# A change to a kernel

A Trainium2 kernel in raw Bass. Each change is traced through the code before it is run; then its result is given, and at the end why.

## The inputs

From the reference program:

~~~python
D_MODEL = 1024
BATCH = 1
SEQ = 256
DEPTH = 2
CONV_WIDTH = 512
CONV_K = 3
SSM_WIDTH = 512
SSM_GROUP = 16
SSM_GROUPS = SSM_WIDTH // SSM_GROUP
SSM_STATE = 64
DT_MIN = 0.001
DT_MAX = 0.1
ATTN_HEADS = 8
HEAD_DIM = 64
ATTN_WIDTH = ATTN_HEADS * HEAD_DIM
IDX_HEADS = 4
IDX_DIM = 64
TOPK_MAX = 256
Q_BLOCK = 128
ROPE_THETA = 10000.0
N_BRANCH = 3
D_FF_DENSE = 2816
N_EXPERTS = 8
TOP_K_EXPERTS = 2
D_FF_EXPERT = 3584
N_DENSE_LAYERS = (DEPTH + 1) // 2
N_MOE_LAYERS = DEPTH // 2
EPS = 1e-6
IN_SIZES = (CONV_WIDTH, CONV_WIDTH, CONV_WIDTH, SSM_WIDTH, ATTN_WIDTH, HEAD_DIM, HEAD_DIM,
            IDX_HEADS * IDX_DIM, IDX_DIM, IDX_HEADS, N_BRANCH * D_MODEL)
IN_COLS = sum(IN_SIZES)
kernel_name = "hybrid_conv_s5_dsa_moe_block"
~~~

## The kernel

This version passes the check below. Parts that the changes do not touch are left out, as marked.

~~~python
from contextlib import ExitStack
import numpy as np
import concourse.bass as bass
from concourse import mybir
ALU = mybir.AluOpType
ACT = mybir.ActivationFunctionType
F32 = mybir.dt.float32
F32R = mybir.dt.float32r
I32 = mybir.dt.int32
AX_X = mybir.AxisListType.X
P = 128
D = 1024
SEQ = 256
BLOCKS = SEQ // P
DEPTH = 2
KD = D // P
# ... lines 17 to 26 left out
FF_DENSE = 2816
EXPERTS = 8
FF_EXPERT = 3584
EPS = 1e-6
SLOTS = 96
ROUNDS = -(-SEQ // SLOTS)
TILE = 32
TILES = SLOTS // TILE
NEG = -1e30
DEAD = -3e38
HALF = 512
WIDE = HALF * TILES // 4
# ... lines 39 to 42 left out
DENSE_W = 256
DENSE_STRIPES = FF_DENSE // DENSE_W
MOE_STRIPES = FF_EXPERT // HALF
MIX_CHUNKS = 35
DENSE_CHUNKS = 3 * DENSE_STRIPES
MOE_CHUNKS = 6 * MOE_STRIPES
# ... lines 49 to 71 left out
def mixer_stream(w_in, w_out_a, w_out_b, w_out_c, w_glu, w_o, layer):
    wi = w_in[layer].rearrange("(k p) n -> p k n", p=P)
    stripe = lambda col, width: [(wi[:, 4 * h:4 * h + 4, col:col + width], (4, width)) for h in range(2)]
# ... lines 75 to 87 left out
    def step(self, ins):
        ins.then_inc(self.sem, 1)
        self.n += 1
# ... lines 91 to 95 left out
def trunk(nc, x, gains, w_in, par, w_glu, w_out_a, w_out_b, w_out_c, w_o, rope, slot_ids, ffn_w1, ffn_w3, ffn_w2,
          router_w, moe_w1, moe_w3, moe_w2, table_store, out):
    with ExitStack() as ctx:
# ... lines 99 to 102 left out
        ps = ctx.enter_context(nc.psum_tensor("ps", [P, 8, HALF], F32))
# ... lines 104 to 172 left out
        hidT = sb("hidT", [P, 3 * HALF], F32, ffn)[:, 0:WIDE]
        xgT_all = sb("xgT", [P, 2 * KD, P], F32, ffn)
        xgT = xgT_all[:, 0:KD, 0:SLOTS]
        y_hi = sb("y_hi", [P, D], F32R, ffn)[0:SLOTS]
        y_lo = sb("y_lo", [P, D], F32R, ffn)[0:SLOTS]
# ... lines 178 to 183 left out
        pick = sb("pick", [P, BLOCKS, P], F32, ffn)[:, :, 0:SLOTS]
        pickT = sb("pickT", [P, BLOCKS, P], F32R, ffn)[0:SLOTS]
        xg_tok = sb("xg_tok", [P, D], F32, ffn)[0:SLOTS]
        rt = sb("rt", [P, 10, BLOCKS, EXPERTS], F32, ffn)
        rt8 = sb("rt8", [P, BLOCKS, 8], F32, ffn)
# ... lines 189 to 195 left out
        y_sb = sb("y_sb", [P, D], F32, ffn)[0:SLOTS]
# ... lines 197 to 202 left out
        last_hidT = xgT_all[:, KD:2 * KD, :].rearrange("p k n -> p (k n)")[:, 0:WIDE]
        raw_full = [sem(f"raw_full{i}") for i in range(RAW)]
        hi_done, lo_done, used = sem("hi_done"), sem("lo_done"), sem("used")
        dve_step, pool_step = sem("dve_step"), sem("pool_step")
        names = """gain_loaded0 gain_loaded1 gain_loaded2 gain_loaded3 x_loaded0 x_loaded1 consts zero_made upper_made rope_loaded par_loaded0 par_loaded1 rates_loaded
# ... lines 208 to 215 left out
            table_loaded0 table_loaded1 bu_ps
            transfer_done folded bT_ps bT_copied aT_ps aT_copied arow_ps ba_done k0_ps k0_copied pads_zero
            scanned rotated y_ps skip_done gelu_done yg_hi_done yg_lo_done glu_sig yb_made yb_hi_done yb_lo_done
# ... lines 219 to 225 stand in the diff
        y_rows = nc.dram_tensor("y_rows", ((EXPERTS - 1) * SLOTS, D), F32, kind="Internal").ap()
        h_rows = table_store.rearrange("j (p two) n -> (j p) (two n)", two=2)[0:SEQ, :]
        block = ctx.enter_context(nc.Block())
        streams = [mixer_stream(w_in, w_out_a, w_out_b, w_out_c, w_glu, w_o, layer) for layer in range(DEPTH)]
        ACC_FIRST = 1 + 2 * BLOCKS + 4
        def acc_before(rnd, e):
# ... lines 232 to 237 stand in the diff
            return t.rearrange("p (k n) -> p k n", k=4)
        def slot_view(buf, n, shape):
            k, w = shape
            return buf[:, n % (RAW if buf is raw else SPLIT), 0:k * w].rearrange("p (k n) -> p k n", k=k)
        def split_hi(act, n, turns=0, width=CHUNK):
            act.wait_ge(raw_full[n % RAW], 16 * (n // RAW + 1) + 16 * turns)
            if n >= NATIVE + SPLIT - 1:
                act.wait_ge(used, n - SPLIT + 1 + 6 * turns)
            act.activation(w_hi[:, n % SPLIT, 0:width], raw[:, n % RAW, 0:width], ACT.Copy)\
               .then_inc(hi_done, NATIVE + 1 if n == NATIVE else 1)
        def split_lo(dve, n, seen=None, width=CHUNK):
            dve.wait_ge(hi_done, n + 1 if seen is None else seen)
# ... lines 250 to 252 left out
        def value(eng, v):
            return v if isinstance(v, int) else eng.snap(v)
# ... lines 255 to 269 left out
        def ops(eng, own):
            def tt(o, a, b, op):
                own.step(eng.tensor_tensor(o, a, b, op))
            def ts(o, a, c1, op1, c2=None, op2=None):
                own.step(eng.tensor_scalar(o, a, c1, c2, op1, op2) if op2 is not None else
# ... lines 275 to 354 left out
        def s5_powers(eng, own, first=0, last=7):
# ... lines 356 to 369 left out
            for level in range(first, last):
# ... lines 371 to 388 left out
                last = eng.tensor_tensor(dst[:, 1, n:2 * n, :], by_re[:, 1], by_im[:, 0], ALU.add)
# ... lines 390 to 468 left out
        def _(sp):
            for b in range(BLOCKS):
                sp.dma_start(x_tok[:, b, :], x[0][b * P:(b + 1) * P, :]).then_inc(S[f"x_loaded{b}"], 16)
            def load(n, src, dst):
                if n >= RAW:
                    sp.wait_ge(used if n - RAW < NATIVE else lo_done, n - RAW + 1)
# ... lines 475 to 506 left out
            def experts(rnd):
                n = MOE0 + rnd * EXPERTS * MOE_CHUNKS
                def up(m, turns, w, e, t):
                    col = value(sp, t * HALF)
                    for half in range(2):
                        row = value(sp, KD * e + 4 * half)
                        load_at(m + half, turns, w[:, bass.ds(row, 4), bass.ds(col, HALF)], used)
                def down(m, turns, e, t):
                    for half in range(2):
                        row = value(sp, K2 * e + 4 * t + 2 * half)
                        load_at(m + half, turns, w2e[:, bass.ds(row, 2), :], used)
                def expert(e, last):
                    with sp.Fori(1, MOE_STRIPES) as t:
                        turns = MOE_STRIPES * e + t - 1
                        up(n + 4, turns, w1e, e, t)
                        up(n + 6, turns, w3e, e, t)
                        down(n + 8, turns, e, t - 1)
                    turns = MOE_STRIPES * e + MOE_STRIPES - 1
                    if last:
                        down(n + 4, turns, e, MOE_STRIPES - 1)
                        return
                    up(n + 4, turns, w1e, e + 1, 0)
                    up(n + 6, turns, w3e, e + 1, 0)
                    down(n + 8, turns, e, MOE_STRIPES - 1)
# ... lines 531 to 541 left out
            with sp.If(most_tokens > SLOTS):
                for rnd in range(1, ROUNDS):
                    experts(rnd)
                sp.wait_ge(S["acc_done"], acc_before(ROUNDS, 0))
            for i in range(4):
                half, b = i // 2, i % 2
                cols = slice(half * HALF, (half + 1) * HALF)
                sp.wait_ge(S["acc_done"], acc_before(0, EXPERTS - 1) + i + 1)
# ... lines 550 to 553 left out
        def _(pe):
# ... lines 555 to 559 left out
            def whole_columns(n, bank, k0, width, first, last, blocks=range(BLOCKS)):
# ... lines 561 to 566 left out
                if BLOCKS - 1 in blocks:
                    mm.then_inc(used, 1)
            def whole_channels(n, bank, k0, first, last):
# ... lines 570 to 576 left out
                mm.then_inc(used, 1)
            def columns(n, bank, k0, nk, width, first, last, seen=None):
                pe.wait_ge(lo_done, n + 1 if seen is None else seen)
# ... lines 580 to 585 left out
                mm.then_inc(used, 1)
            def channels(n, bank, k0, x_hi, x_lo, first, last):
# ... lines 588 to 598 left out
                mm.then_inc(used, 1)
# ... lines 600 to 602 left out
            def columns_block(n, bank, k0, nk, width, b, ready):
# ... lines 604 to 614 left out
                if b == BLOCKS - 1:
                    mm.then_inc(used, 1)
# ... lines 617 to 629 left out
            def two_rows(n, xs, bank, parts, second_ready=None, between={}):
# ... lines 631 to 640 left out
                for h in range(2):
                    for i, (x_hi, x_lo, k0) in enumerate(xs):
# ... lines 643 to 647 left out
                        if h == 1:
                            mm.then_inc(used, 1)
                        elif i == 1:
                            mm.then_inc(parts, 1)
            def rows(n, k0, x_hi, x_lo, first, last, bank=0, blocks=BLOCKS, seen=None, block0=None,
                     gates_read=None, middle=None):
                pe.wait_ge(lo_done, n + 1 if seen is None else seen)
# ... lines 655 to 668 left out
                mm.then_inc(used, 1)
# ... lines 670 to 686 left out
            def out_quarters(n, k0, x_hi, x_lo, layer):
                pe.wait_ge(lo_done, n + 1)
                for b in range(BLOCKS):
                    tok = slice(b * P, b * P + P)
                    for h in range(2):
# ... lines 692 to 694 left out
                        if (b, h) == (1, 1):
                            mm.then_inc(used, 1)
# ... lines 697 to 829 left out
            def mixer(layer):
# ... lines 831 to 834 left out
                def stripe(c, bank, half, width=HALF):
                    if c0 + c + half < NATIVE:
                        whole_columns(c0 + c + half, bank, 4 * half, width, half == 0, half == 1)
                        return
                    columns(c0 + c + half, bank, 4 * half, 4, width, half == 0, half == 1)
# ... lines 840 to 939 left out
                def first_rows(b):
                    mm = first_rows_block(c0 + C_WO, b, 4 * layer + 2 * b + 1)
                    if b == BLOCKS - 1:
                        mm.then_inc(used, 1)
# ... lines 944 to 1008 left out
            def clear(bank, count):
                for b in range(bank, bank + count):
                    pe.matmul(ps[:, b, 0:P], zero_r[:, :], zero_r[:, :], start=True, stop=False,
                              skip_group_check=True)
            def dense():
                n0 = DENSE0
                def up(n, i, turns, parts=(0, 1)):
                    for which in parts:
                        bank, read = ((0, S["sil_done"]), (1, S["hid_done"]))[which]
                        if i is not None:
                            pe.wait_ge(read, i)
                        pe.wait_ge(lo_done, n + which + 1 + 6 * turns)
                        hi, lo = (slot_view(w, n + which, (KD, DENSE_W)) for w in (w_hi, w_lo))
                        for k in range(KD):
                            for c in range(DENSE_W // P):
                                dst = ps[:, bank, c * SEQ:(c + 1) * SEQ]
                                cols = slice(c * P, (c + 1) * P)
                                pe.matmul(dst, hi[:, k, cols], hT_hi[:, k, :], start=k == 0 and c == 0, stop=False,
                                          skip_group_check=True)
                                pe.matmul(dst, lo[:, k, cols], hT_hi[:, k, :], start=False, stop=False,
                                          skip_group_check=True)
                                mm = pe.matmul(dst, hi[:, k, cols], hT_lo[:, k, :], start=False, stop=k == KD - 1,
                                               skip_group_check=True)
                        mm.then_inc(used, 1)
# ... lines 1033 to 1035 left out
                def first_up():
                    hi, lo = (slot_view(w, n0, (KD, DENSE_W)) for w in (w_hi, w_lo))
                    tiles = [(c, ps[:, 0, c * SEQ:(c + 1) * SEQ], slice(c * P, (c + 1) * P))
                             for c in range(DENSE_W // P)]
                    pe.wait_ge(lo_done, n0 + 1)
# ... lines 1041 to 1053 left out
                    mm.then_inc(used, 1)
# ... lines 1055 to 1057 left out
                up(n0, None, 0, (1,))
                pe.wait_ge(S["zero_made"], 1)
                clear(4, 4)
                pairs = (DENSE_STRIPES - 1) // 2
                def stripe(t, h, spread=False):
                    m = n0 + 2 + 3 * h
                    i = 2 * t + 1 + h
                    up(m, i, t)
                    if spread:
                        spread_a(1)
                    pe.wait_ge(S["hidT_lo_done"], i)
                    rows(m + 2, 0, x_hi, x_lo, False, False, bank=4, seen=m + 3 + 6 * t)
                with pe.Fori(0, pairs - 1) as t:
                    stripe(t, 0)
                    stripe(t, 1)
                turn_a(1)
                stripe(pairs - 1, 0, spread=True)
                up(n0 + 5, DENSE_STRIPES - 1, pairs - 1)
                pe.wait_ge(S["hidT_lo_done"], DENSE_STRIPES - 1)
                two_rows(n0 + DENSE_CHUNKS - 2, ((x_hi, x_lo, 0), (last_hi, last_lo, 0)), 4, S["x_parts"],
                         DENSE_STRIPES)
# ... lines 1079 to 1109 left out
            def experts(rnd):
                n0 = MOE0 + rnd * EXPERTS * MOE_CHUNKS
                e0 = rnd * EXPERTS
                i0 = DENSE_STRIPES + e0 * MOE_STRIPES
                def loaded(m, turns):
                    pe.wait_ge(raw_full[m % RAW], 16 * (m // RAW + 1) + 16 * turns)
                def four_tiles(bank, x_of, w, first, last):
                    for g in range(TILES):
                        pe.matmul(ps[tile_rows(g), bank, 0:WIDE], x_of(g), w[:, 0:WIDE], start=first, stop=last,
                                  skip_group_check=True, tile_position=(0, TILE * g))
                    for g in range(TILES):
                        mm = pe.matmul(ps[SLOTS:P, bank, g * P:(g + 1) * P], x_of(g), w[:, WIDE:HALF],
                                       start=first and g == 0, stop=last, skip_group_check=True,
                                       tile_position=(0, SLOTS))
                    return mm
# ... lines 1125 to 1136 stand in the diff
                            mm = four_tiles(which, lambda g: xgT[:, kk, tile_rows(g)],
                                            slot_view(raw, m, (4, HALF))[:, k, :], kk == 0, kk == KD - 1)
                        mm.then_inc(used, 1)
                def turn_hidden(i):
                    pe.wait_ge(S["hid_done"], i + 1)
# ... lines 1142 to 1149 stand in the diff
                        for k in range(2):
# ... lines 1151 to 1157 stand in the diff
                def last_down(n, i, turns):
                    pe.wait_ge(S["hidT_copied"], i - DENSE_STRIPES)
                    for half in range(2):
                        for chunk in range(2):
                            m = n + chunk
                            if half == 0:
                                loaded(m, turns)
                            for k in range(2):
                                mm = four_tiles(2 + half, hidden_tile(last_hidT, 2 * chunk + k),
                                                slot_view(raw, m, (2, D))[:, k, half * HALF:(half + 1) * HALF],
                                                False, chunk == 1 and k == 1)
                            if half == 1:
                                mm.then_inc(used, 1)
# ... lines 1171 to 1177 stand in the diff
                        for b in range(BLOCKS):
                            mm = pe.matmul(ps[:, 6 + k // 4, (k % 4) * P:(k % 4) * P + SLOTS],
                                           h_all[:, b, k * P:k * P + P], pick[:, b, :],
                                           start=k % 4 == 0 and b == 0, stop=b == 1, skip_group_check=True)
                        if k % 4 == 3:
                            mm.then_inc(S["gather_ps"], 1)
                def find_tokens(e):
                    pe.wait_ge(S["tokens_made"], 1)
                    pe.wait_ge(S["pick_done"], BLOCKS * (e0 + e + 1))
                    for b in range(BLOCKS):
                        mm = pe.matmul(ps[0:SLOTS, 5, 0:1], pick[:, b, :], token_id[:, b:b + 1], start=b == 0,
                                       stop=b == 1, skip_group_check=True)
                    mm.then_inc(S["token_ps"], 1)
                def turn_gathered(e):
                    pe.wait_ge(S["xg_loaded"], 16 * (e0 + e))
                    for k in range(KD):
                        tr = pe.transpose(ps[:, 6 + k // 4, (k % 4) * P:(k % 4) * P + SLOTS],
                                          xg_tok[:, k * P:k * P + P], ident[0:SLOTS, 0:SLOTS])
# ... lines 1196 to 1201 stand in the diff
                def scatter(e, last):
                    scattered = scattered_before(rnd, e)
                    pe.wait_ge(S["pickT_done"], scattered + 1)
                    for half in range(2):
                        pe.wait_ge(S["y_lo_done"], 4 * scattered + 2 * half + 2)
                        for b in range(BLOCKS):
                            dst = ps[:, 2 + half if b == 0 else 6 + half, :]
                            pe.matmul(dst, pickT[:, b, :], y_hi[:, half * HALF:(half + 1) * HALF], start=True,
                                      stop=False, skip_group_check=True)
                            mm = pe.matmul(dst, pickT[:, b, :], y_lo[:, half * HALF:(half + 1) * HALF], start=False,
                                           stop=True, skip_group_check=True)
# ... lines 1213 to 1274 stand in the diff
            mixer(0)
            dense()
# ... lines 1277 to 1281 left out
            with pe.If(most_tokens > SLOTS):
# ... lines 1283 to 1285 left out
        def _(act):
# ... lines 1287 to 1318 left out
            def sigmoid_gate(layer, c, k, half):
                act.wait_ge(used, MIX0[layer] + c + 2)
                if k >= 4:
                    act.wait_ge(S["mixed_done"], 5 * layer + 1)
                elif k >= 2:
# ... lines 1324 to 1350 left out
            def yc_hi(layer):
                act.wait_ge(S["o_copied"], 4 * (layer + 1))
                act.wait_ge(used, MIX0[layer] + C_OA + 2)
# ... lines 1354 to 1369 left out
            def mixer(layer):
# ... lines 1371 to 1404 left out
                def copy_index():
                    act.wait_ge(used, c0 + C_KV + 2)
# ... lines 1407 to 1438 left out
                def square_queries():
                    act.wait_ge(used, c0 + C_Q + 2)
                    act.activation(squares[:, :, 0:HALF], ps[:, 2:4, :], ACT.Square).then_inc(S["sq_done"], 1)
                def copy_queries():
                    act.wait_ge(used, c0 + C_Q + 2)
# ... lines 1444 to 1447 left out
                def copy_su():
                    act.wait_ge(used, c0 + C_SU + 2)
                    act.activation(flat(su[:, :, :]), banks(0, 2), ACT.Copy).then_inc(S["su_copied"], 1)
                def copy_u():
                    act.wait_ge(used, c0 + C_AU + 2)
# ... lines 1453 to 1484 left out
                def sigmoid_glu():
                    act.wait_ge(used, c0 + C_GLU + 1)
# ... lines 1487 to 1575 left out
            def silu(i, after, width=HALF):
                act.wait_ge(used, after)
                act.wait_ge(S["hid_done"], i)
                act.activation(sil[:, 0:width], ps[:, 0, 0:width], ACT.Silu).then_inc(S["sil_done"], 1)
            def dense():
                n = DENSE0
                def made_hi(i, rows_used):
                    act.wait_ge(S["hid_done"], i + 1)
                    if rows_used is not None:
                        act.wait_ge(used, rows_used)
# ... lines 1586 to 1600 left out
                with act.Fori(0, (DENSE_STRIPES - 3) // 2) as t:
# ... lines 1602 to 1608 left out
                last = n + 5 + 6 * ((DENSE_STRIPES - 3) // 2)
                i = DENSE_STRIPES - 2
# ... lines 1611 to 1640 left out
            def experts(rnd):
                n0 = MOE0 + rnd * EXPERTS * MOE_CHUNKS
                e0 = rnd * EXPERTS
                i0 = DENSE_STRIPES + e0 * MOE_STRIPES
# ... lines 1645 to 1651 stand in the diff
                    act.wait_ge(S["rows_stored"], 16 * e + 16)
                    rows = y_sb[:, :].rearrange("s (h n) -> s h n", h=2)
                    act.activation(rows[:, :, 0:WIDE], ps[0:SLOTS, 2:4, 0:WIDE], ACT.Copy).then_inc(S["y_taken"], 1)
                    for g in range(TILES):
                        act.activation(rows[tile_rows(g), :, WIDE:HALF], ps[SLOTS:P, 2:4, g * P:(g + 1) * P],
                                       ACT.Copy).then_inc(S["y_taken"], 1)
                def y(e, half):
                    at = half * HALF
                    moved = value(act, 6 * scattered_before(rnd, e) + 3 * half + 3)
                    act.activation(y_hi[:, at:at + WIDE], ps[0:SLOTS, 2 + half, 0:WIDE], ACT.Copy)\
                       .then_inc(S["y_hi_done"], 1)
                    for g in range(TILES):
                        act.activation(y_sb[tile_rows(g), at + WIDE:at + HALF],
                                       ps[SLOTS:P, 2 + half, g * P:(g + 1) * P], ACT.Copy)\
                           .then_inc(S["y_moved"], 1)
                    act.wait_ge(S["y_moved"], moved)
                    act.activation(y_hi[:, at + WIDE:at + HALF], y_sb[:, at + WIDE:at + HALF], ACT.Copy)\
                       .then_inc(S["y_hi_done"], 1)
                def expert(e, last):
                    i = i0 + MOE_STRIPES * e
                    turns = MOE_STRIPES * e
                    up(i, 1, turns)
                    if last or rnd > 0:
                        act.wait_ge(S["pickT_ps"], scattered_before(rnd, e) + 1)
                        act.activation(flat(pickT[:, :, :]), ps[0:SLOTS, 5, 0:2 * P], ACT.Copy)\
                           .then_inc(S["pickT_done"], 1)
                    with act.Fori(2, MOE_STRIPES) as t:
# ... lines 1679 to 1684 stand in the diff
                        if rnd == 0:
                            rows_out(e)
                        else:
# ... lines 1688 to 1694 left out
                    act.wait_ge(used, n0 + 6 + 6 * (turns + t))
# ... lines 1696 to 1699 left out
                silu(i0, n0 + 2, WIDE)
                with act.Fori(0, EXPERTS - 1) as e:
                    expert(e, False)
                expert(EXPERTS - 1, True)
# ... lines 1704 to 1710 left out
            with act.If(most_tokens > SLOTS):
# ... lines 1712 to 1714 left out
        def _(dve):
            own = Chain(dve, dve_step)
            def add(i, b, half, bank, after=None):
                if (b, half) == (1, 1):
                    dve.wait_ge(used, after)
# ... lines 1720 to 1741 left out
            def enter(i, bank, after, gains, turned_bank):
# ... lines 1743 to 1747 left out
                add(i, 1, 1, bank, after)
# ... lines 1749 to 1805 left out
            def conv_output(layer):
                dve.wait_ge(used, MIX0[layer] + C_AB + 2)
# ... lines 1808 to 1876 left out
            def merge_gate(layer, branch, c):
                dve.wait_ge(S["gate_done"], 6 * layer + 2 * (branch + 1))
                for b in range(BLOCKS):
                    if b == 0:
                        dve.wait_ge(S["branch_block0"], 2 * layer + branch + 1)
                    else:
                        dve.wait_ge(used, MIX0[layer] + c + 2)
# ... lines 1884 to 1889 left out
            def merge_last(layer, q):
# ... lines 1891 to 1895 left out
                else:
                    dve.wait_ge(used, MIX0[layer] + C_OB + 2)
# ... lines 1898 to 1905 left out
            def mixer(layer):
# ... lines 1907 to 1945 left out
                def conv_input():
                    dve.wait_ge(used, c0 + C_AC + 2)
# ... lines 1948 to 2050 left out
            def times_up(sil_seen, w3_used, turned, width=HALF, lows=None):
                dve.wait_ge(S["sil_done"], sil_seen)
                dve.wait_ge(used, w3_used)
# ... lines 2054 to 2059 left out
            def dense():
# ... lines 2061 to 2076 left out
                with dve.Fori(0, (DENSE_STRIPES - 3) // 2) as t:
# ... lines 2078 to 2087 left out
                m = n + 7 + 6 * ((DENSE_STRIPES - 3) // 2)
                i = DENSE_STRIPES - 2
# ... lines 2090 to 2099 left out
            def route():
# ... lines 2101 to 2122 left out
                for b in range(BLOCKS):
                    own.step(dve.max(rt8[:, b, :], lg[:, b, :]))
                own.join()
                first, second = (rt8[:, :, k:k + 1].broadcast_to([P, BLOCKS, EXPERTS]) for k in range(2))
                own.step(dve.tensor_tensor(gt, lg, second, ALU.is_gt))
                own.step(dve.tensor_tensor(eq, lg, second, ALU.is_equal))
                own.step(dve.tensor_tensor(shifted_l, lg, first, ALU.subtract))
# ... lines 2130 to 2142 left out
                dve.memset(slot_of[:, :, :], -1.0).then_inc(S["acc_done"], 1)
                dve.wait_ge(S["acc_done"], 1)
# ... lines 2145 to 2148 left out
            def choice_gates():
# ... lines 2150 to 2157 left out
                dve.tensor_copy(most_i[:, :], most[0:1, :]).then_inc(S["most_done"], 1)
                own.step(dve.tensor_scalar(token_id[:, 0:1], ps[:, 2, 24:25], -1.0, None, ALU.add))
                dve.tensor_scalar(token_id[:, 1:2], ps[:, 2, 24:25], float(P - 1), None, ALU.add)\
# ... lines 2161 to 2167 stand in the diff
                    ids = slot_id[:, 0, 0:SLOTS]
                    if rnd == 0:
                        ins = dve.tensor_scalar(pick[:, b, :], ids, slot, None, ALU.is_equal)
                    else:
                        ins = dve.tensor_scalar(pick[:, b, :], ids, float(rnd * SLOTS), slot, ALU.add, ALU.is_equal)
                    ins.then_inc(S["pick_done"], 1)
            def experts(rnd):
                n0 = MOE0 + rnd * EXPERTS * MOE_CHUNKS
                e0 = rnd * EXPERTS
                i0 = DENSE_STRIPES + e0 * MOE_STRIPES
# ... lines 2178 to 2184 stand in the diff
                    dve.tensor_copy(token_of[0:SLOTS, :], ps[0:SLOTS, 5, 0:1]).then_inc(S["token_done"], 1)
                def hidden(seen, dst=hidT):
                    dve.wait_ge(S["hidT_ps"], seen)
                    dve.tensor_copy(dst, ps[:, 4, 0:WIDE]).then_inc(S["hidT_copied"], 1)
                def stripe(i, t, turns):
                    this = value(dve, i + t + 1)
                    turned = value(dve, i + t - DENSE_STRIPES)
                    w3_at = value(dve, n0 + 8 + 6 * turns)
                    hidden(turned)
                    times_up(this, w3_at, turned, WIDE)
                def y(e, half):
                    done = 4 * scattered_before(rnd, e) + 2 * half
                    first, second = value(dve, done + 1), value(dve, done + 2)
                    at = half * HALF
                    dve.wait_ge(S["y_hi_done"], first)
                    dve.tensor_tensor(y_lo[:, at:at + WIDE], ps[0:SLOTS, 2 + half, 0:WIDE],
                                      y_hi[:, at:at + WIDE].bitcast(F32), ALU.subtract).then_inc(S["y_lo_done"], 1)
                    dve.wait_ge(S["y_hi_done"], second)
                    dve.tensor_tensor(y_lo[:, at + WIDE:at + HALF], y_sb[:, at + WIDE:at + HALF],
                                      y_hi[:, at + WIDE:at + HALF].bitcast(F32), ALU.subtract)\
                       .then_inc(S["y_lo_done"], 1)
                def add_to_x(e, last=False):
                    e_at, a_at = value(dve, scattered_before(rnd, e) + 1), value(dve, acc_before(rnd, e))
                    if last:
                        dve.wait_ge(S["scatter_half"], rnd + 1)
                    else:
                        dve.wait_ge(S["scatter_ps"], e_at)
                    dve.wait_ge(S["acc_done"], a_at)
                    for half in range(2):
                        if last and half == 1:
                            dve.wait_ge(S["scatter_ps"], e_at)
                        for b in range(BLOCKS):
                            dst = x_tok[:, b, half * HALF:(half + 1) * HALF]
                            dve.scalar_tensor_tensor(dst, ps[:, 2 + half if b == 0 else 6 + half, :],
                                                     gate_of[:, b, bass.ds(e, 1)], dst, ALU.mult, ALU.add)\
                               .then_inc(S["acc_done"], 1)
                def add_rows(k, b):
                    if (k, b) == (0, 0):
                        dve.wait_ge(S["y_loaded"], 16 * 2 * BLOCKS)
                    if k > 0:
# ... lines 2225 to 2276 stand in the diff
            mixer(1)
            route()
# ... lines 2279 to 2281 left out
            with dve.If(most_tokens > SLOTS):
# ... lines 2283 to 2285 left out
        def _(pool):
# ... lines 2287 to 2367 left out
            def places():
                rows, held, count, so_far, which, part = (place[:, k] for k in range(6))
                last = EXPERTS - 1
                for b in range(BLOCKS):
                    own.step(pool.tensor_scalar(rows[:, b, :], slot_id[:, 0, 0:EXPERTS], float(SLOTS), 1.0, ALU.mult,
                                                ALU.add))
                own.step(pool.tensor_scalar(held, slot_of[:, :, 0:EXPERTS], float(SLOTS), None, ALU.is_lt))
# ... lines 2375 to 2384 left out
                for k in range(2):
                    own.then(pool.tensor_scalar(which, count, float(k + 1), None, ALU.is_equal))
                    own.then(pool.tensor_tensor(which, which, held, ALU.mult))
                    for per_expert, per_choice in ((rows, row_f[:, k, :]), (gate_of[:, :, :], gate_of_choice[:, k, :])):
                        own.then(pool.tensor_tensor(part, which, per_expert, ALU.mult))
                        own.then(pool.tensor_tensor(part[:, :, 0:4], part[:, :, 0:4], part[:, :, 4:8], ALU.add))
                        own.then(pool.tensor_tensor(part[:, :, 0:2], part[:, :, 0:2], part[:, :, 2:4], ALU.add))
                        own.then(pool.tensor_tensor(per_choice, part[:, :, 0], part[:, :, 1], ALU.add))
                own.then(pool.tensor_scalar(row_f[:, :, :], row_f[:, :, :], -1.0, 0.0, ALU.add, ALU.max))
# ... lines 2394 to 2400 stand in the diff
                    s5_rates(pool, own, 0)
                    s5_angles(pool, own, 0)
# ... lines 2403 to 2464 left out
            for e in range(1, EXPERTS):
# ... lines 2466 to 2468 left out
                pool.wait_ge(S["gather_ps"], 2 * e)
                pool.indirect_dma_start(xg_tok[:, :], None, h_rows,
                                        bass.IndirectOffsetOnAxis(token_of[0:SLOTS, 0:1], 0))\
# ... lines 2472 to 2533 left out
~~~

## The check

Each version is built for the chip and then run in the instruction-level simulator with its race detector on. The run must end, and the outputs must be finite and agree with the reference within bounds. A version can fail by a data race, a semaphore race, a deadlock, NaN or inf, wrong values, a read of memory that it has not written, or a refusal by the build. The simulator fills memory that was never written with NaN and refuses most reads of bytes that still belong to an earlier tile. The race detector takes semaphore waits and drains, with what follows from them, as order. Queue order serves between TensorE's matmuls and transposes, except in the row-tile case below; on another engine it does not order a compute instruction's write after an earlier compute instruction's read, whatever the distance. It also counts as data races, when nothing orders them, two engines on one PSUM bank and 32-partition quadrant, reads included; two matmuls from different row tiles of one tiling mode into one bank and quadrant; and two Pool instructions in which different Q7 cores both read or both write the same 16 partitions, the cores being counted from each operand's start partition. A wait on an engine's compute instruction covers its earlier compute instructions. Most reads of SBUF or PSUM bytes last written under another tensor's name are refused, padding included.

## Change 1, to the kernel above

~~~diff
--- before.py
+++ after.py
@@ -219,7 +219,7 @@
             sil_done hid_done hidT_ps hidT_hi_done hidT_lo_done
             router_loaded
             logits_ps exp_r picked rank_ps slots_done most_done top_r
-            pick_done gather_ps xg_first xg_second hidT_copied y_moved pickT_ps pickT_done y_hi_done y_lo_done scatter_ps acc_done
+            pick_done gather_ps xg_first xg_second hidT_copied y_moved y_clear pickT_ps pickT_done y_hi_done y_lo_done scatter_ps acc_done
             router_scaled triangle_done inv_done h_rows_made tokens_made token_ps token_done xg_loaded
             y_half scatter_half y_taken rows_stored places_made y_loaded""".split()
         S = {n: sem(n) for n in names}
@@ -232,6 +232,10 @@
             return 1 + 2 * BLOCKS if rnd == 0 else ACC_FIRST + 4 * (EXPERTS * (rnd - 1) + e)
         def scattered_before(rnd, e):
             return 0 if rnd == 0 else 1 + EXPERTS * (rnd - 1) + e
+        def picked_before(rnd, e):
+            if rnd == 0:
+                return BLOCKS * (EXPERTS + 1) if isinstance(e, int) and e == EXPERTS - 1 else BLOCKS * e
+            return BLOCKS * (EXPERTS + 2 + EXPERTS * (rnd - 1) + e)
         def tile_rows(g):
             return slice(TILE * g, TILE * g + TILE)
         def quarters(t):
@@ -1125,12 +1129,12 @@
                 def hidden_tile(t, c):
                     return lambda g: (t[:, c * P + TILE * g:c * P + TILE * g + TILE] if c < TILES else
                                       t[:, g * P + SLOTS:(g + 1) * P])
-                def up(n, which, i, turns, other_half=False):
+                def up(n, which, i, turns):
                     pe.wait_ge(S["hid_done"] if which else S["sil_done"], i)
                     for half in range(2):
                         m = n + half
-                        if half == 1 and other_half:
-                            pe.wait_ge(S["xg_second"], 1)
+                        if which == 0:
+                            pe.wait_ge(S["xg_second" if half else "xg_first"], i - DENSE_STRIPES + 1)
                         loaded(m, turns)
                         for k in range(4):
                             kk = 4 * half + k
@@ -1142,8 +1146,9 @@
                     for k in range(TILES):
                         tr = pe.transpose(ps[:, 4, k * P:k * P + P], hid[:, k * P:k * P + P], ident[:, :])
                     tr.then_inc(S["hidT_ps"], 1)
-                def down(n, i, turns, first=False, middle=None):
+                def down(n, i, turns, middle=None):
                     pe.wait_ge(S["hidT_copied"], i - DENSE_STRIPES)
+                    pe.wait_ge(S["y_clear"], i - DENSE_STRIPES)
                     for chunk in range(2):
                         m = n + chunk
                         loaded(m, turns)
@@ -1151,7 +1156,7 @@
                             for half in range(2):
                                 mm = four_tiles(2 + half, hidden_tile(hidT, 2 * chunk + k),
                                                 slot_view(raw, m, (2, D))[:, k, half * HALF:(half + 1) * HALF],
-                                                first and chunk == 0 and k == 0, False)
+                                                False, False)
                             if middle is not None and chunk == 0 and k == 0:
                                 middle()
                         mm.then_inc(used, 1)
@@ -1171,7 +1176,7 @@
                         if half == 0:
                             mm.then_inc(S["y_half"], 1)
                 def gather(e):
-                    pe.wait_ge(S["pick_done"], BLOCKS * (e0 + e + 1))
+                    pe.wait_ge(S["pick_done"], picked_before(rnd, e) + BLOCKS)
                     if rnd == 0:
                         pe.wait_ge(S["h_rows_made"], BLOCKS)
                     for k in range(KD):
@@ -1196,6 +1201,7 @@
                         if k % 4 == 3:
                             tr.then_inc(S["gather_ps"], 1)
                 def turn_pick(e):
+                    pe.wait_ge(S["pick_done"], picked_before(rnd, e) + BLOCKS)
                     for b in range(BLOCKS):
                         tr = pe.transpose(ps[0:SLOTS, 5, b * P:b * P + P], pick[:, b, :], ident[:, :])
                     tr.then_inc(S["pickT_ps"], 1)
@@ -1213,62 +1219,46 @@
                         if last and half == 0:
                             mm.then_inc(S["scatter_half"], 1)
                     mm.then_inc(S["scatter_ps"], 1)
-                def step(i, turns, middle=None, after=None):
+                def step(i, turns, middle=None):
                     up(n0 + 4, 0, i + 1, turns)
                     turn_hidden(i)
-                    if middle is not None:
-                        middle()
                     up(n0 + 6, 1, i + 1, turns)
-                    if after is not None:
-                        after()
-                def expert(e, last):
+                    down(n0 + 8, i + 1, turns, middle)
+                def expert(e):
                     i = i0 + MOE_STRIPES * e
                     turns = MOE_STRIPES * e
-                    step(i, turns)
                     if rnd == 0:
-                        pe.wait_ge(S["y_taken"], 1 + 4 * e)
+                        find_tokens(e + 1)
                     else:
-                        pe.wait_ge(S["acc_done"], acc_before(rnd, e))
-                    down(n0 + 8, i + 1, turns, first=True)
-                    if last or rnd > 0:
                         turn_pick(e)
-                    first = 2
-                    if rnd == 0 and not last:
-                        first = 3
-                        step(i + 1, turns + 1, middle=lambda: find_tokens(e + 1))
-                        down(n0 + 8, i + 2, turns + 1)
-                    with pe.Fori(first, MOE_STRIPES - 1) as t:
-                        step(i + t - 1, turns + t - 1)
-                        down(n0 + 8, i + t, turns + t - 1)
-                    t = MOE_STRIPES - 1
-                    def next_tokens():
-                        if not last and rnd == 0:
-                            turn_gathered(e + 1)
-                        elif not last:
-                            pe.wait_ge(S["pickT_done"], scattered_before(rnd, e) + 1)
-                            gather(e + 1)
-                    step(i + t - 1, turns + t - 1, after=next_tokens)
-                    down(n0 + 8, i + t, turns + t - 1, middle=(lambda: turn_hidden(i + t)) if last else None)
-                    if last:
-                        last_down(n0 + 4, i + t + 1, turns + t)
+                    with pe.Fori(0, 2) as t:
+                        step(i + t, turns + t)
+                    if rnd == 0:
+                        turn_gathered(e + 1)
                     else:
-                        pe.wait_ge(S["xg_first"], e0 + e + 2)
-                        pe.wait_ge(S["xg_second"], e0 + e + 2)
+                        gather(e + 1)
+                    with pe.Fori(2, MOE_STRIPES) as t:
                         step(i + t, turns + t)
-                        down(n0 + 8, i + t + 1, turns + t)
-                    if last or rnd > 0:
-                        scatter(e, last)
+                    if rnd > 0:
+                        scatter(e, False)
+                def last_expert():
+                    e, t = EXPERTS - 1, MOE_STRIPES - 2
+                    i = i0 + MOE_STRIPES * e
+                    turns = MOE_STRIPES * e
+                    turn_pick(e)
+                    with pe.Fori(0, t) as j:
+                        step(i + j, turns + j)
+                    step(i + t, turns + t, lambda: turn_hidden(i + t + 1))
+                    last_down(n0 + 4, i + t + 2, turns + t + 1)
+                    scatter(e, True)
                 if rnd > 0:
                     pe.wait_ge(S["acc_done"], acc_before(rnd, 0))
                 gather(0)
-                pe.wait_ge(S["xg_first"], e0 + 1)
-                if rnd > 0:
-                    pe.wait_ge(S["xg_second"], e0 + 1)
-                up(n0, 0, i0, 0, rnd == 0)
+                up(n0, 0, i0, 0)
                 up(n0 + 2, 1, i0, 0)
                 with pe.Fori(0, EXPERTS - 1) as e:
-                    expert(e, False)
-                expert(EXPERTS - 1, True)
+                    expert(e)
+                last_expert()
             pe.wait_ge(S["consts"], 3)
             for _ in range(18):
                 pe.matmul(ps[:, 7, 0:P], ident[:, :], ident[:, :], start=True, stop=True, skip_group_check=True)
@@ -1645,7 +1635,7 @@
                 def xg(e):
                     act.wait_ge(S["gather_ps"], 2 * (e0 + e) + 1)
                     act.activation(xgT[:, 0:4, :], quarters(ps[:, 6, :])[:, :, 0:SLOTS], ACT.Copy)\
-                       .then_inc(S["xg_first"], 1)
+                       .then_inc(S["xg_first"], MOE_STRIPES)
                 def up(i, t, turns):
                     silu(i + t, n0 + 6 + 6 * turns, WIDE)
                 def rows_out(e):
@@ -1679,6 +1669,7 @@
                         up(i, t, turns + t - 1)
                     t = MOE_STRIPES - 1
                     if not last:
+                        act.wait_ge(used, n0 + 8 + 6 * (turns + t - 1))
                         xg(e + 1)
                         up(i, t + 1, turns + t)
                         act.wait_ge(used, n0 + 10 + 6 * (turns + t))
@@ -2161,7 +2152,6 @@
                    .then_inc(S["tokens_made"], 1)
                 own.join()
                 dve.wait_ge(S["tokens_made"], 1)
-                dve.memset(rt8[:, :, :], 0.0).then_inc(S["y_taken"], 1)
             def pick_slots(e, rnd):
                 for b in range(BLOCKS):
                     slot = slot_of[:, b, bass.ds(e, 1)]
@@ -2178,7 +2168,8 @@
                 def xg(e):
                     seen = value(dve, 2 * (e0 + e) + 2)
                     dve.wait_ge(S["gather_ps"], seen)
-                    dve.tensor_copy(xgT[:, 4:8, :], quarters(ps[:, 7, :])[:, :, 0:SLOTS]).then_inc(S["xg_second"], 1)
+                    dve.tensor_copy(xgT[:, 4:8, :], quarters(ps[:, 7, :])[:, :, 0:SLOTS])\
+                       .then_inc(S["xg_second"], MOE_STRIPES)
                 def tokens(e):
                     seen = value(dve, e0 + e)
                     dve.wait_ge(S["token_ps"], seen)
@@ -2225,52 +2216,62 @@
                         dve.wait_ge(S["acc_done"], 1 + BLOCKS * k)
                     dve.scalar_tensor_tensor(x_tok[:, b, :], y_back[:, b, k, :], gate_of_choice[:, k, b:b + 1],
                                              x_tok[:, b, :], ALU.mult, ALU.add).then_inc(S["acc_done"], 1)
-                def expert(e, last):
+                def clear():
+                    dve.memset(ps[:, 2:4, 0:WIDE], 0.0).then_inc(S["y_clear"], MOE_STRIPES)
+                def expert(e):
                     i = i0 + MOE_STRIPES * e
                     turns = MOE_STRIPES * e
-                    stripe(i, 1, turns)
-                    if not last:
-                        if rnd > 0:
-                            dve.wait_ge(S["pickT_ps"], value(dve, scattered_before(rnd, e) + 1))
+                    if rnd == 0:
+                        tokens(e + 1)
+                        pick_slots(value(dve, e + 2), rnd)
+                    else:
+                        dve.wait_ge(S["pickT_ps"], value(dve, scattered_before(rnd, e) + 1))
                         pick_slots(value(dve, e + 1), rnd)
-                    first = 2
-                    if rnd == 0 and not last:
-                        first = 3
-                        stripe(i, 2, turns + 1)
-                        tokens(e + 1)
-                    with dve.Fori(first, MOE_STRIPES - 1) as t:
+                    with dve.Fori(1, MOE_STRIPES) as t:
                         stripe(i, t, turns + t - 1)
-                    t = MOE_STRIPES - 1
-                    if last and rnd == 0:
-                        add_rows(0, 0)
-                    stripe(i, t, turns + t - 1)
-                    if last:
-                        hidden(value(dve, i + t + 1 - DENSE_STRIPES), last_hidT)
-                        if rnd == 0:
-                            add_rows(0, 1)
-                            add_rows(1, 0)
-                        y(e, 0)
-                        if rnd == 0:
-                            add_rows(1, 1)
-                        y(e, 1)
-                        add_to_x(e, True)
-                        return
+                    dve.wait_ge(used, value(dve, n0 + 8 + 6 * (turns + MOE_STRIPES - 2)))
                     xg(e + 1)
-                    stripe(i, t + 1, turns + t)
-                    if rnd > 0:
+                    stripe(i, MOE_STRIPES, turns + MOE_STRIPES - 1)
+                    if rnd == 0:
+                        dve.wait_ge(S["y_taken"], value(dve, 4 * e + 4))
+                    else:
                         y(e, 0)
                         y(e, 1)
                         add_to_x(e)
+                        dve.wait_ge(S["acc_done"], value(dve, acc_before(rnd, e) + 4))
+                    clear()
+                def last_expert():
+                    e, t = EXPERTS - 1, MOE_STRIPES - 1
+                    i = i0 + MOE_STRIPES * e
+                    turns = MOE_STRIPES * e
+                    if rnd == 0:
+                        pick_slots(e, rnd)
+                    with dve.Fori(1, t) as j:
+                        stripe(i, j, turns + j - 1)
+                    if rnd == 0:
+                        add_rows(0, 0)
+                    stripe(i, t, turns + t - 1)
+                    hidden(value(dve, i + t + 1 - DENSE_STRIPES), last_hidT)
+                    if rnd == 0:
+                        add_rows(0, 1)
+                        add_rows(1, 0)
+                    y(e, 0)
+                    if rnd == 0:
+                        add_rows(1, 1)
+                    y(e, 1)
+                    add_to_x(e, True)
                 dve.wait_ge(S["router_loaded"], 48)
                 pick_slots(0, rnd)
                 xg(0)
                 if rnd == 0:
+                    pick_slots(1, rnd)
                     choice_gates()
+                clear()
                 times_up(i0 + 1, n0 + 4, i0 - DENSE_STRIPES if rnd else None, WIDE,
                          lows=None if rnd else DENSE_STRIPES)
                 with dve.Fori(0, EXPERTS - 1) as e:
-                    expert(e, False)
-                expert(EXPERTS - 1, True)
+                    expert(e)
+                last_expert()
             gate_sq = flat(gate[:, :, :]).rearrange("p (b h d) -> p b h d", b=BLOCKS, d=HD)[:, :, 0:10, :]
             mixer(0)
             dense()
@@ -2394,7 +2395,7 @@
                 pool.tensor_copy(row_of_choice[:, :, :], row_f[:, :, :]).then_inc(S["places_made"], 1)
                 pool.wait_ge(S["places_made"], 1)
             def store_y(e):
-                pool.wait_ge(S["y_taken"], 1 + 4 * (e + 1))
+                pool.wait_ge(S["y_taken"], 4 * (e + 1))
                 pool.dma_start(y_rows[e * SLOTS:(e + 1) * SLOTS, :], y_sb[:, :]).then_inc(S["rows_stored"], 16)
             def mixer(layer):
                 if layer == 0:
~~~

### Trace

1. Hunks in order.
 - Names: adds semaphore `y_clear`.
 - Helpers: adds `picked_before`, the count for `pick_done`.
 - PE `up`: for `which == 0` it waits on `xg_first`/`xg_second` at `i - DENSE_STRIPES + 1`.
 - PE `down`: gains a `y_clear` wait and loses `start=True` on banks 2, 3.
 - PE `gather`, `turn_pick`: new `pick_done` counts.
 - PE `step`, `expert`, `last_expert`: restructured. `find_tokens` and `turn_pick` move to the expert's start, the gather goes after two steps.
 - ACT `xg`: increments by 7, and a `used` wait precedes `xg(e + 1)`.
 - DVE `choice_gates`: the `rt8` memset with its `y_taken` increment is gone. DVE `xg` increments by 7.
 - DVE `clear`, `expert`, `last_expert`: memset of `ps[:, 2:4, 0:WIDE]`, and picks run one expert ahead in round 0.
 - Pool `store_y`: the count drops by one.

2. Accumulation without `start=True`. WIDE = 512*3/4 = 384. `four_tiles` writes `ps[tile_rows(g), bank, 0:WIDE]` on partitions 0-95 and `ps[SLOTS:P, bank, g*P:(g+1)*P]` for g = 0..2, which is columns 0-383 of partitions 96-127. The memset covers exactly columns 0-383 on 128 partitions of both banks. The Trainium skill's PSUM page says a VectorE write leaves the written bits alone, and that a zero seed with no `first_mm` is right on trn2: a set bit adds onto 0, a clear bit overwrites. Each product fills a full quadrant of 32 partitions, and with the zero seed mixed stale bits do no harm. The destination is fp32, legal for VectorE.

3. `y_clear` counts. MOE_STRIPES = 7, DENSE_STRIPES = 11. Round 0, expert 0: `down(n0 + 8, i + 1, ...)` waits for 1..7, and the initial clear gives 7. Expert 1 waits for 8..14; the clear after expert 0 gives 14. Expert 7's six `down` calls wait for 50..55 against 56. Round 1: i0 = 67, first wait 57, initial clear gives 63. All are met, and each needs the right clear.

4. Is a clear ordered against readers and writers of banks 2 and 3?
 - Round 0, after expert e: ACT's `rows_out` follows `used >= n0+10+6*(turns+6)`, the end of step 6's down. It makes 4 increments, and DVE waits for `4 * e + 4`. PE's next write there waits for `y_clear`.
 - First clear: `choice_gates` reads `ps[:, 2, 24:25]` on DVE, and a queue does not order a later write. The printed `tokens_made` increment sits on the last such read and `dve.wait_ge(S["tokens_made"], 1)` remains after it. That orders them.
 - Round 1 start: PE waits for `acc_done >= acc_before(1,0)` = 9 (1 + 4 rows + 4 adds) before `gather(0)`, and DVE's `xg(0)` waits for that gather.
 - Round 1, after expert e: the new wait `acc_before + 4` covers `add_to_x`.
 Any ACT use of these banks during routing is in omitted lines and cannot be checked.

5. `xg_first`/`xg_second`. `up(n0, 0, i0, 0)` waits for 1, and `xg(0)` gives 7. Steps t = 0..5 wait for t + 2 = 2..7. Step 6, the next expert's first stripe, waits for 8 and needs `xg(1)`. For expert 6 step 6: 50 against 56. Correct.

6. Overwriting `xgT` while the old expert's ups still read it? The gather is now after step 1, so `gather_ps` alone no longer protects it. `used` after both first ups is n0+4. Step s adds 2, 2, 2. The new wait n0+8+6*(turns+5) is the end of step 5's w3 up, the last read of the old tokens. Both ACT and DVE have this wait. PE reaches it without the new xg: step 5 needs hid_done i+6, made by DVE's stripe 5 inside `Fori(1, 7)`. No cycle.

7. Banks 6, 7. `turn_gathered(e+1)` writes after step 1 of expert e; the last readers were `xg(e)`, which PE waited for in `up`. In later rounds `scatter(e)` writes 6, 7 after step 6 waited for `xg(e+1)`, and the next gather follows a `down` whose `y_clear` comes after the adds. Ordered.

8. `pick` counts, round 0. Initial `pick_slots(0)` gives 2, `pick_slots(1)` gives 4. The second overwrite of `pick` follows DVE's `gather_ps >= 2`, the end of PE's reads. Expert 0: `find_tokens(1)` waits for 4, `tokens(1)` waits for `token_ps >= 1`, then `pick_slots(2)` gives 6. Middle, expert 3: find_tokens waits for 10, present is 4+6 = 10. Expert 6: waits for 16, present 16, and afterwards 18. Last expert: another pick gives 20; `turn_pick(7)` waits for 18+2 = 20. Round 1: gather(0) waits for 20+2, gather(1) for 24, expert 7 for 36, with eight calls giving 36. Round 2 starts from 36.

9. Expert 6 in round 0 calls `pick_slots(value(dve, e + 2), rnd)` with index 8. Is `slot_of[:, b, bass.ds(8, 1)]` in bounds? The allocation is omitted. `places` writes `slot_of[:, :, 0:EXPERTS]` beside the unsliced `gate_of[:, :, :]`, which indicates that slot_of is wider than 8. `dve.memset(slot_of[:, :, :], -1.0)` fills it all, so a ninth column would be written and match no slot. The result of that pick is not read: `pick_slots(e, rnd)` replaces it before `turn_pick`. This remains the open risk, as the width is not printed.

10. Write after write on `pick` between index 8 and index 7: PE waits for later `hid_done` and DVE for the `hidT_ps` that follows, so a wait chain lies between. Bank 5: `find_tokens(e+1)` overwrites what `tokens(e)` read; its `pick_done` wait is on picks issued after that read. For e = 0, ACT's earlier uses are covered by the `xg_first` wait. `turn_pick(7)` follows pick 20, after `tokens(7)`.

11. `token_of` rewritten while the indirect DMA for e reads it? `turn_gathered(e)` waited for `xg_loaded >= 16*e`, and DVE's `xg(e)` waited for its `gather_ps` before `tokens(e+1)`. `xg_tok` is guarded by Pool's `gather_ps >= 2 * e`.

12. `y_taken`: 4 per expert from `rows_out`, nothing from the removed memset. Pool waits for 4*(e+1), DVE for 4*e+4. PE's old wait went with it. An omitted wait on this name would matter; none is printed.

13. Dropped `pickT_done` before gather in later rounds: gather touches `pick` and banks 6, 7. `scatter` itself still waits for `pickT_done`, so turn_pick(e+1) cannot overwrite bank 5 early. ACT's pickT copy waits for `pickT_ps`, now issued earlier, and turn_pick(e+1) comes after scatter(e) has read pickT.

14. Last expert: Fori(0,5) gives steps 0..4, then step 5 with `turn_hidden(i+6)` as middle, then `last_down(n0+4, i+7, turns+6)`. DVE runs stripes 1..5, 6, then `hidden(i+7-11)`. Step 5's down waits for `hidT_copied` i+6-11, supplied by stripe 6. Counts and chunk order match.

15. Weighing. A correction to step 9: Pool reads that slice of `slot_of` rather than writing it; the inference about width stands. No race or cycle was found. The riskiest new access is the clear of banks 2 and 3, closed by `dve.wait_ge(S["y_taken"], ...)`, `tokens_made` and the `acc_done` wait. The remaining doubt is index 8, where an eight-wide tensor would give an out-of-bounds access. The forecast is a pass.

Verdict before the run: it passes the check (chance of passing: 77 in 100).

### Result

The version passed the check. It also gave the right result on a Trainium2 chip.

## Why change 1 passed

A near version failed with a data race:

~~~text
PsumBankConflict: PSUM bank conflict (core 0): DVE WRITE(ps) and the earlier PE WRITE(ps) both use PSUM bank 3, partitions 0-31, and nothing orders them: the earlier instruction is PE instruction #3987 and engine DVE is only synchronized with PE instructions through #3983.
Prior Instruction I-4483 :  PE Matmult out=[dt.float32@ps_set+1536:[[4096, 128], [1, 512]]] in=[dt.float32r@hT_hi_set:[[2048, 128], [1, 512]], dt.float32r@hT_hi_set:[[2048, 128], [1, 128]]] start_tensor_calc=True stop_tensor_calc=True tile_size=(128, 128) tile_position=(0, 0) 
Current Instruction I-9578 : DVE Memset out=[dt.float32@ps_set+1024:[[4096, 128], [512, 2], [1, 384]]] mode=Const constant=0  update:S[y_clear]+=7
~~~

From that version to this one:

~~~diff
--- before.py
+++ after.py
@@ -2263,9 +2263,9 @@
                 dve.wait_ge(S["router_loaded"], 48)
                 pick_slots(0, rnd)
-                clear()
                 xg(0)
                 if rnd == 0:
                     pick_slots(1, rnd)
                     choice_gates()
+                clear()
                 times_up(i0 + 1, n0 + 4, i0 - DENSE_STRIPES if rnd else None, WIDE,
                          lows=None if rnd else DENSE_STRIPES)
~~~

The tightest place is the first zeroing of banks 2 and 3. `clear()` issues `dve.memset(ps[:, 2:4, 0:WIDE], 0.0)`, which must not run while PE may still be writing those banks. In this version it follows `xg(0)`, whose `dve.wait_ge(S["gather_ps"], seen)` has seen = 2 in round 0. `gather(0)` sits behind PE's earlier matmuls, and by the check's stated rule a wait on an engine's compute instruction covers its earlier compute instructions. In round 0 `choice_gates()` also comes first, and `tokens_made` completes its reads of `ps[:, 2, 24:25]`.

The near version called `clear()` before `xg(0)`. Its message names the pair: Matmult I-4483 into bank 3 at `ps_set+1536`, which is PE #3987, and Memset I-9578 with `y_clear+=7`, while DVE was synchronized only through #3983. That matmul's source line is not printed. The old kernel had no such memset: its first `down` used `start=True` on PE itself.

The clears at the end of an expert follow `y_taken` at 4e + 4 or `acc_done` at `acc_before(rnd, e) + 4`, and the next `down` on PE starts only past `y_clear`. The first clear of a later round follows `xg(0)`, as in round 0. The seed is sound by the PSUM page: zero is right whether a written bit is set or clear. The bank and quadrant conflict rule is in the check, and that page records it as a real hardware error. The near version was not run on a chip.

The trace in hindsight. The forecast was right, but the decisive order was closed only in part. Step 4 tests the first clear against DVE's own bank 2 reads through `tokens_made`. It names `xg(0)`'s wait on the gather for round 1 alone, and never asks which earlier PE write to bank 3 round 0 must wait out. `gather_ps >= 2` answers that. Step 15's list of closing lines omits it too.

Step 9 is false in "`places` writes `slot_of[:, :, 0:EXPERTS]`": it is the input of `pool.tensor_scalar(held, ...)`, a read, as step 15 corrects. The recounts of steps 3, 5, 6, 8 and 14 hold.

Step 9's width of `slot_of` rested on a left-out allocation. The simulator pass settles that index 8 was accepted there. Steps 4 and 12 left unseen ACT uses and waits open; no fault was reported.

To carry over. When a PE `start=True` is replaced by a VectorE memset of the accumulation banks, check the first memset against every earlier PE write to those banks and name the DVE wait on a later PE instruction that covers them.
